# A change to a kernel

A Trainium2 kernel in Tile. Each change is traced through the code before it is run; then its result is given, and at the end why.

## The inputs

From the reference program:

~~~python
D_MODEL = 1024
BATCH = 1
SEQ = 1024
DEPTH = 1
DEC_BATCH = 1
DEC_SEQ = 64
PAST_LEN = 1024
CHUNK = 64
Q_BLOCK = 128
HEAD_DIM = 64
DIFF_HEADS = 4
SB_HEADS = 8
DIFF_WIDTH = DIFF_HEADS * 2 * HEAD_DIM
SB_WIDTH = SB_HEADS * HEAD_DIM
MIX_WIDTH = DIFF_WIDTH + SB_WIDTH
IN_WIDTH = 3 * MIX_WIDTH
D_FF = 4 * D_MODEL
EPS = 1e-6
NEG = -1e30
kernel_name = 'hymba_diff_stickbreaking_streaming_step'
_drawn_inputs = setup_inputs
def setup_inputs(seed: int = 0) -> dict:
    key = jax.random.key(seed)
    ks = jax.random.split(key, 24)
    f32 = jnp.float32
    nrm = lambda k, shape, s: jax.random.normal(k, shape, f32) * s
    gain = lambda k, shape: 1.0 + 0.1 * jax.random.normal(k, shape, f32)
    return {
        'x_prompt': nrm(ks[0], (BATCH, SEQ, D_MODEL), 1.0),
        'x_sample': nrm(ks[1], (DEC_BATCH, DEC_SEQ, D_MODEL), 1.0),
        'c_prompt': nrm(ks[2], (BATCH, D_MODEL), 1.0),
        'c_sample': nrm(ks[3], (DEC_BATCH, D_MODEL), 1.0),
        'cache_diff_k': nrm(ks[4], (DEPTH, DEC_BATCH, PAST_LEN, DIFF_HEADS, 2 * HEAD_DIM), 1.0),
        'cache_diff_v': nrm(ks[5], (DEPTH, DEC_BATCH, PAST_LEN, DIFF_HEADS, 2 * HEAD_DIM), 1.0),
        'cache_sb_k': nrm(ks[6], (DEPTH, DEC_BATCH, PAST_LEN, SB_HEADS, HEAD_DIM), 1.0),
        'cache_sb_v': nrm(ks[7], (DEPTH, DEC_BATCH, PAST_LEN, SB_HEADS, HEAD_DIM), 1.0),
        'w_ada': nrm(ks[8], (DEPTH, D_MODEL, 6 * D_MODEL), 0.2 * D_MODEL ** -0.5),
        'b_ada': nrm(ks[9], (DEPTH, 6 * D_MODEL), 0.02),
        'g_pre_mix': gain(ks[10], (DEPTH, D_MODEL)),
        'g_post_mix': gain(ks[11], (DEPTH, D_MODEL)),
        'w_in': nrm(ks[12], (DEPTH, D_MODEL, IN_WIDTH), D_MODEL ** -0.5),
        'lambda_q1': nrm(ks[13], (DEPTH, HEAD_DIM), 0.1),
        'lambda_k1': nrm(ks[14], (DEPTH, HEAD_DIM), 0.1),
        'lambda_q2': nrm(ks[15], (DEPTH, HEAD_DIM), 0.1),
        'lambda_k2': nrm(ks[16], (DEPTH, HEAD_DIM), 0.1),
        'diff_subln_g': gain(ks[17], (DEPTH, 2 * HEAD_DIM)),
        'w_out': nrm(ks[18], (DEPTH, MIX_WIDTH, D_MODEL), MIX_WIDTH ** -0.5),
        'g_pre_ffn': gain(ks[19], (DEPTH, D_MODEL)),
        'g_post_ffn': gain(ks[20], (DEPTH, D_MODEL)),
        'w_up': nrm(ks[21], (DEPTH, D_MODEL, D_FF), D_MODEL ** -0.5),
        'w_down': nrm(ks[22], (DEPTH, D_FF, D_MODEL), D_FF ** -0.5),
    }
def setup_inputs(seed=0):
    import zlib
    import numpy as np
    out = dict(_drawn_inputs(seed))
    spreads = {}
    factors = {'cache_sb_k': 8.0,
     'cache_sb_v': 5.734,
     'g_post_mix': 4.371,
     'lambda_q1': 8.0,
     'lambda_k1': 8.0,
     'lambda_q2': 8.0,
     'lambda_k2': 8.0,
     'diff_subln_g': 5.767,
     'g_pre_ffn': 3.845,
     'g_post_ffn': 4.733}
    for name, (base, spread) in spreads.items():
        noise = np.random.default_rng([zlib.crc32(name.encode()), seed]).standard_normal(out[name].shape)
        drawn = base * np.exp(spread * noise) if base else spread * noise
        out[name] = __import__('jax').numpy.asarray(drawn.astype(out[name].dtype))
    for name, factor in factors.items():
        out[name] = (out[name] * factor).astype(out[name].dtype)
    return out
~~~

## The kernel

This version passes the check below. Parts that the changes do not touch are left out, as marked.

~~~python
from contextlib import ExitStack
import numpy as np
import concourse.bass as bass
import concourse.tile as tile
from concourse import mybir
from concourse.masks import make_identity
F32 = mybir.dt.float32
F32R = mybir.dt.float32r
BF16 = mybir.dt.bfloat16
AF = mybir.ActivationFunctionType
ALU = mybir.AluOpType
P = 128
D = 1024
KT = D // P
TP = 1024
TS = 64
PAST = 1024
DFF = 4096
EPS = 1e-6
LAM_INIT = 0.2
BIG = 1e30
GRP = ((0, 384), (384, 384), (768, 320))
NTT = 9
def fr(ap):
    return ap.bitcast(F32)
def build(tc, I, O):
    nc = tc.nc
    ctx = ExitStack()
    sb = ctx.enter_context(tc.tile_pool(name="sb", bufs=1))
    pp = ctx.enter_context(tc.tile_pool(name="pp", bufs=2, space=bass.MemoryType.PSUM))
    dr = ctx.enter_context(tc.tile_pool(name="dr", bufs=1, space=bass.MemoryType.DRAM))
    at = tc.tile_pool(name="at", bufs=1)
    atp = at.__enter__()
    BUFS = dict(h=6, w=6, raw=3, qk=10, v=2, s=11)
    def big(name, tag, shape, dt=F32R):
        return sb.tile(shape, dt, tag=tag, name=name, bufs=BUFS[tag])
    def small(shape, name, tag, dt=F32, bufs=2):
        return sb.tile(shape, dt, tag=tag, name=name, bufs=bufs)
    def brief(shape, name, tag, dt=F32, bufs=2):
        return atp.tile(shape, dt, tag=tag, name=name, bufs=bufs)
    def bank(name, tag):
        return pp.tile([P, 512], F32, tag=tag, name=name)
    load = nc.sync.dma_start
    mm = nc.tensor.matmul
    def split(src, hi, lo, eh=None, el=None):
        (eh or nc.scalar.copy)(hi, src)
        (el or nc.vector).tensor_tensor(lo, src, fr(hi), ALU.subtract)
    def halves(name, n=2):
        return [big(f"{name}_{i}", "s", [P, 512], F32) for i in range(n)]
    ident = sb.tile([P, P], F32, name="ident")
    make_identity(nc, ident)
    mhalf = sb.tile([P, 1], F32, name="mhalf")
    nc.vector.memset(mhalf, -0.5)
    zero = brief([P, P], "zero", "od")
    nc.vector.memset(zero, 0.0)
    def rstd(ss, rows, name, add=EPS, inv=1.0 / D):
        r = small([P, 1], name, "rs", bufs=4)
        nc.gpsimd.tensor_scalar(r[:rows], ss, inv, add, ALU.mult, ALU.add)
        nc.gpsimd.tensor_tensor(r[:rows], r[:rows], mhalf[:rows], ALU.pow)
        return r
    def sumsq(srcs, rows, name, scratch):
        ss = small([P, 2], name, "ss", bufs=4)
        for i, (a, jk) in enumerate(zip(srcs, scratch)):
            nc.scalar.activation(jk[:rows, : a.shape[-1]], a, AF.Square, accum_out=ss[:rows, i : i + 1])
        if len(srcs) == 2:
            nc.gpsimd.tensor_tensor(ss[:rows, 0:1], ss[:rows, 0:1], ss[:rows, 1:2], ALU.add)
        return ss[:rows, 0:1]
    x_p = I["x_prompt"].rearrange("b t d -> (b t) d")
    x_s = I["x_sample"].rearrange("b t d -> (b t) d")
    def x_rows(m):
        return (x_p[m * P : (m + 1) * P, :], P) if m < 8 else (x_s, TS)
    def load_halves(tiles, src, rows):
        for i, t in enumerate(tiles):
            load(t[:rows], src[:, 512 * i : 512 * i + 512])
    def group_tiles(name):
        return [[big(f"{name}{c}{g}", "h", [P, KT, 384]) for c in "hl"] for g in range(3)]
    cs = brief([33, P], "cs", "mx", bufs=1)
    colT = sb.tile([P, 33], F32, name="colT")
    load(cs[0:8], I["g_pre_mix"].rearrange("o (k p) -> (o k) p", p=P))
# ... lines 80 to 83 left out
    sel = sb.tile([5, 2], F32, name="sel")
    load(sel, I["sel"])
    def norm_rows(xs, rows, name):
        xn = halves("xn" + name)
        r = rstd(sumsq([x[:rows] for x in xs], rows, "ss" + name, xn), rows, "rs" + name)
        for x, y in zip(xs, xn):
            nc.scalar.activation(y[:rows], x[:rows], AF.Copy, scale=r[:rows])
        return xn
    def rows_T(xn, rows, name, evac):
        for half in range(2):
            ps = bank(f"pt{name}{half}", "tr")
            for i in range(4):
                nc.tensor.transpose(ps[:, i * P : i * P + rows], xn[half][:rows, i * P : (i + 1) * P], ident[:rows, :rows])
            evac(half, ps.rearrange("p (k c) -> p k c", k=4)[:, :, :rows])
    def norm_inplace(m):
        src, rows = x_rows(m)
        if m < 3:
            xs = halves(f"x{m}")
            load_halves(xs, src, rows)
        else:
            x = big(f"x{m}", "qk" if m < 8 else "v", [P, 1024], F32)
            load(x[:rows], src)
            xs = [x[:, :512], x[:, 512:]]
        jk = [small([P, 512], f"jk{m}{i}", "ah") for i in range(2)]
        r = rstd(sumsq([x[:rows] for x in xs], rows, f"ssa{m}", jk), rows, f"rsa{m}")
        for x in xs:
            nc.gpsimd.tensor_scalar(x[:rows], x[:rows], r[:rows], None, ALU.mult)
        return xs
    xn = [norm_inplace(m) for m in range(3)]
    ps = bank("pcol", "pj")
    nc.tensor.transpose(ps[:, :33], cs, ident[:33, :33])
    nc.vector.tensor_copy(colT, ps[:, :33])
    gsub = sb.tile([P, 1], F32, name="gsub")
    nc.vector.tensor_scalar(gsub, colT[:, 16:17], 1.0 - LAM_INIT, None, ALU.mult)
    sc = sb.tile([P, KT, 2], F32, name="sc")
    cv = colT[:, 17:33].rearrange("p (j k) -> p k j", j=2)
    nc.scalar.activation(sc, cv, AF.Sigmoid)
    nc.vector.tensor_tensor(sc, sc, cv, ALU.mult)
    sc4 = sb.tile([P, KT, 4], F32R, name="sc4")
    nc.scalar.copy(sc4[:, :, 0:2], sc)
    nc.vector.tensor_tensor(sc4[:, :, 2:4], sc, fr(sc4[:, :, 0:2]), ALU.subtract)
    lam4 = small([P, 4, 64], "lam4", "ah")
    for i, n in enumerate(("lambda_q1", "lambda_k1", "lambda_q2", "lambda_k2")):
        load(lam4[:, i, :], I[n][0].partition_broadcast(P))
    nlam = sb.tile([P, 1], F32, name="nlam")
    lsum = sb.tile([P, 2], F32, name="lsum")
    for i in range(2):
        nc.vector.tensor_tensor(lam4[:, 2 * i, :], lam4[:, 2 * i, :], lam4[:, 2 * i + 1, :], ALU.mult)
        nc.scalar.activation(lam4[:, 2 * i + 1, :], lam4[:, 2 * i, :], AF.Copy, accum_out=lsum[:, i : i + 1])
    nc.scalar.activation(lsum, lsum, AF.Exp)
    nc.vector.tensor_tensor(nlam, lsum[:, 1:2], lsum[:, 0:1], ALU.subtract)
    nc.vector.tensor_scalar(nlam, nlam, -LAM_INIT, None, ALU.add)
    sgn = sb.tile([P, 1], F32, name="sgn")
    nc.vector.memset(sgn, 1.0)
    nc.vector.tensor_copy(sgn[64:128], nlam[64:128])
    gD = dr.tile([4, 5, 512], F32, name="gD")
    w_ada = I["w_ada"][0].rearrange("(k p) n -> p k n", p=P)
    def ada_rows(c0, exact, name):
        R = small([5, 512], "R" + name, "al")
        ps = bank("pa" + name, "pj")
        if exact:
            nc.vector.memset(R, 0.0)
        load(R[4:5, :], I["b_ada"][:, c0 : c0 + 512])
        for q in range(4):
            raw = big(f"ar{name}{q}", "qk" if exact else "raw", [P, 2, 512], F32)
            load(raw, w_ada[:, 2 * q : 2 * q + 2, c0 : c0 + 512])
            if exact:
                for i in range(2):
                    k = 2 * q + i
                    mm(ps[0:2, :], lhsT=sc[:, k, :], rhs=raw[:, i, :], start=(k == 0), stop=(k == 7))
            else:
                hi, lo = big(f"ah{name}{q}", "w", [P, 2, 512]), big(f"al{name}{q}", "w", [P, 2, 512])
                split(raw, hi, lo)
                for i in range(2):
                    k = 2 * q + i
                    mm(ps[0:4, :], lhsT=sc4[:, k, :], rhs=hi[:, i, :], start=(k == 0), stop=False)
                    mm(ps[0:4, :], lhsT=sc4[:, k, :], rhs=lo[:, i, :], start=False, stop=(k == 7))
                    yield 0.43
        nc.vector.tensor_copy(R[0 : 2 if exact else 4], ps[0 : 2 if exact else 4])
        return R
    def ada_cols(R, name):
        ps = bank("pc" + name, "pj")
        for i in range(4):
            mm(ps[:, 2 * i : 2 * i + 2], lhsT=R[:, i * P : (i + 1) * P], rhs=sel[:, 0:2], start=True, stop=True)
        return ps[:, 0:8].rearrange("p (k j) -> p k j", j=2)
    def modulation(first, exact, gcol, name):
        A = sb.tile([P, KT, 2], F32, name="A" + name)
        B = sb.tile([P, KT, 2], F32, name="B" + name)
        def gen():
            for half in range(2):
                ks = slice(4 * half, 4 * half + 4)
                R = yield from ada_rows(first + 512 * half, exact, f"{name}s{half}")
                nc.vector.tensor_copy(B[:, ks, :], ada_cols(R, f"{name}s{half}"))
                R = yield from ada_rows(first + D + 512 * half, exact, f"{name}g{half}")
                gb = colT[:, gcol + 4 * half : gcol + 4 * half + 4].unsqueeze(2).broadcast_to([P, 4, 2])
                nc.vector.scalar_tensor_tensor(A[:, ks, :], ada_cols(R, f"{name}g{half}"), 1.0, gb, ALU.add, ALU.mult)
        return A, B, gen()
    def gate_rows(first, name, slot):
        for half in range(2):
            R = yield from ada_rows(first + 512 * half, False, f"{name}{half}")
            load(gD[2 * slot + half], R)
    def gate(gpost, name, slot, tag):
        GG = big("G" + name, tag, [P, 2, 1024], F32)
        for j, rows in ((0, P), (1, TS)):
            load(GG[:rows, j], gpost[0].partition_broadcast(rows))
        for half in range(2):
            R = small([5, 512], f"RG{name}{half}", "al")
            load(R, gD[2 * slot + half])
            cols = slice(512 * half, 512 * half + 512)
            for j, rows in ((0, P), (1, TS)):
                ps = bank(f"pg{name}{half}{rows}", "pj")
                mm(ps[:rows, :], lhsT=sel[:, j : j + 1].broadcast_to([5, rows]), rhs=R, start=True, stop=True)
                nc.vector.tensor_tensor(GG[:rows, j, cols], ps[:rows, :], GG[:rows, j, cols], ALU.mult)
        return GG
    A1, B1, g_ = modulation(0, True, 0, "m1")
    for _ in g_:
        pass
    def split_T(xt, dst, m, rows):
        g, off = m // 3, (m % 3) * P
        for i, x in enumerate(xt):
            ks = slice(4 * i, 4 * i + 4)
            hi, lo = (a[:, ks, off : off + rows] for a in dst[g])
            split(x[:, :, :rows], hi, lo)
            if m == 8:
                nc.vector.tensor_tensor(dst[g][0][:, ks, 320:384], x[:, :, :rows], fr(hi), ALU.subtract)
    def modulated_T(xn, m, A, B, dst, name):
        rows, j = x_rows(m)[1], int(m == 8)
        xt = [a.rearrange("p (k c) -> p k c", k=4) for a in halves(f"xt{name}")]
        def evac(half, ps):
            for i in range(4):
                k = 4 * half + i
                o, a, b = xt[half][:, i, :rows], A[:, k, j : j + 1], B[:, k, j : j + 1]
                if half == 0:
                    nc.vector.tensor_scalar(o, ps[:, i], a, b, ALU.mult, ALU.add)
                else:
                    nc.scalar.activation(o, ps[:, i], AF.Identity, bias=b, scale=a)
        rows_T(xn, rows, name, evac)
        split_T(xt, dst, m, rows)
    hT = group_tiles("h1")
    for m in range(3):
        modulated_T(xn[m], m, A1, B1, hT, f"a{m}")
    w_in = I["w_in"][0].rearrange("(k p) n -> p k n", p=P)
    mixD = dr.tile([KT, P, TP + TS], F32, name="mixD")
    xD = dr.tile([NTT, P, D], F32, name="xD")
    smD = dr.tile([8, P, 2, TS], F32, name="smD")
    smV = dr.tile([8, TS, P], F32, name="smV")
    bd = atp.tile([P, 2, P], F32R, name="bd")
    for i in range(2):
        nc.scalar.copy(bd[:, i, :], zero)
    def weights(src, shape, name, tags=("w", "w"), el=None):
        raw = big(name + "r", "raw", shape, F32)
        hi, lo = big(name + "h", tags[0], shape), big(name + "l", tags[1], shape)
        load(raw, src)
        split(raw, hi, lo, el=el or nc.gpsimd)
        return hi, lo
    def dense_T(ps, w, act, g, per=1):
        n = GRP[g][1]
        (wh, wl), (hh, hl) = w, act[g]
        for k in range(KT):
            mm(ps[:, :n], lhsT=wh[:, k, :], rhs=hh[:, k, :n], start=(k == 0), stop=False)
            mm(ps[:, :n], lhsT=wh[:, k, :], rhs=hl[:, k, :n], start=False, stop=False)
            mm(ps[:, :n], lhsT=wl[:, k, :], rhs=hh[:, k, :n], start=False, stop=(k == 7))
            yield 3 * n / 2400
    def unit_cols(u):
        return (u * P, 512 + u * P, 1024 + u * P) if u < 4 else tuple(1536 + 512 * i + (u - 4) * P for i in range(3))
    def family(u):
        return (0, u * P) if u < 4 else (1, (u - 4) * P)
# ... lines 251 to 256 left out
        c0, n = GRP[g]
# ... lines 258 to 271 left out
    U = [dict() for _ in range(8)]
    def proj_weights(u, i):
        c = unit_cols(u)[i]
        return weights(w_in[:, :, c : c + P], [P, KT, P], f"w{'qkv'[i]}{u}")
    def proj_q(u, g, wq):
        c0, n = GRP[g]
        qs = -0.125 if u < 4 else 0.125
        if g == 0:
            U[u]["Q"] = [big(f"Q{u}{m}", "qk", [P, TP]) for m in range(2)]
        Q = U[u]["Q"]
        ps = bank(f"pq{u}{g}", "pj")
        yield from dense_T(ps, wq, hT, g)
        w = min(n, TP - c0)
        for m in range(2):
            r, o = slice(64 * m, 64 * m + 64), slice(64 - 64 * m, 128 - 64 * m)
            nc.scalar.mul(Q[m][r, c0 : c0 + w], ps[r, :w], qs)
            nc.vector.scalar_tensor_tensor(Q[m][o, c0 : c0 + w], ps[r, :w], qs, fr(Q[m][r, c0 : c0 + w]), ALU.mult, ALU.subtract)
        if g == 2:
            qsm = brief([P, TS], f"qsm{u}", "ms", bufs=1)
            nc.scalar.mul(qsm, ps[:, 256:320], qs)
            load(smD[u, :, 0, :], qsm)
    def proj_k(u, g, wk):
        c0, n = GRP[g]
        if g == 0:
            U[u]["Kd"] = [big(f"K{u}{m}", "qk", [P, TP]) for m in range(2)]
            U[u]["Kl"] = big(f"Kl{u}", "qk", [P, TP])
        Kd, Kl = U[u]["Kd"], U[u]["Kl"]
        ps = bank(f"pk{u}{g}", "pj")
        yield from dense_T(ps, wk, hT, g)
        w = min(n, TP - c0)
        cols = slice(c0, c0 + w)
        kf = small([P, 384], f"kf{u}{g}", "kf", bufs=2)
        nc.scalar.copy(kf[:, :n], ps[:, :n])
        for m in range(2):
            r, o = slice(64 * m, 64 * m + 64), slice(64 - 64 * m, 128 - 64 * m)
            nc.scalar.copy(Kd[m][r, cols], ps[r, :w])
            nc.scalar.copy(Kd[m][o, cols], ps[r, :w])
            nc.vector.tensor_tensor(Kl[r, cols], ps[r, :w], fr(Kd[m][r, cols]), ALU.subtract)
        if g == 2:
            load(smD[u, :, 1, :], kf[:, 256:320])
        natural(kf, u, g, kout, f"k{u}{g}")
        yield 0.33
    def proj_v(u, g, wv):
        c0, n = GRP[g]
        if g == 0:
            U[u]["V"] = big(f"V{u}", "v", [P, 8, 2, P])
        V = U[u]["V"]
        ps = bank(f"pv{u}{g}", "pj")
        yield from dense_T(ps, wv, hT, g)
        vf = small([P, 384], f"vf{u}{g}", "kf", bufs=2)
        nc.scalar.copy(vf[:, :n], ps[:, :n])
        ptv, o = natural(vf, u, g, vout, f"v{u}{g}")
        if g == 2:
            load(smV[u], o[:TS, 2])
        ms = slice(3 * g, min(3 * g + 3, 8))
        src = ptv[:, : ms.stop - ms.start]
        if u < 4:
            h_, l_ = V[:, ms, 0, :], V[:, ms, 1, :]
        else:
            q4 = V.rearrange("p m a (b d) -> p m (a b) d", b=2)
            h_, l_ = q4[:, ms, 0::3, :], q4[:, ms, 1:3, :]
            src = src.rearrange("p t (a d) -> p t a d", a=2)
        split(src, h_, l_)
        yield 0.33
    def proj(u):
        wq, wk = proj_weights(u, 0), proj_weights(u, 1)
        for g in range(3):
            yield from proj_q(u, g, wq)
        wv = proj_weights(u, 2)
        for g in range(3):
            yield from proj_k(u, g, wk)
        for g in range(3):
            yield from proj_v(u, g, wv)
    def qk(u, m, t, c0, w, name):
        S = U[u]
        ps = bank(name, "qk")
        r, qt = slice(64 * m, 64 * m + 64), slice(P * t, P * t + P)
        mm(ps[:, :w], lhsT=S["Q"][m][:, qt], rhs=S["Kd"][m][:, c0 : c0 + w], start=True, stop=False)
        mm(ps[:, :w], lhsT=S["Q"][m][r, qt], rhs=S["Kl"][r, c0 : c0 + w], start=False, stop=True)
        return ps[:, :w]
    def chunks(W):
        return [(c, min(512, W - c)) for c in range(0, W, 512)]
    def transposed(srcs, name, kr=P):
        pt = bank("pt" + name, "tr")
        for i, a in enumerate(srcs):
            nc.tensor.transpose(pt[:kr, i * P : (i + 1) * P], a, ident)
        n = len(srcs) * P
        ah, al = (small([P, 512], f"{x}{name}", x, F32R, bufs=2) for x in ("ah", "al"))
        split(pt[:kr, :n], ah[:kr, :n], al[:kr, :n])
        return ah, al
    def apply_rows(po, parts, values):
        n = sum(len(p[0]) for p in parts)
        done = 0
        pend = []
        def times(ah, al, blocks, kr):
            nonlocal done
            for i in range(len(blocks)):
                v = values(done)
                mm(po[:, 0:256], lhsT=ah[:kr, i * P : (i + 1) * P], rhs=v.rearrange("p a d -> p (a d)"), start=(done == 0), stop=False, skip_group_check=True)
                mm(po[:, 0:P], lhsT=al[:kr, i * P : (i + 1) * P], rhs=v[:, 0, :], start=False, stop=(done == n - 1), skip_group_check=True)
                done += 1
        for blocks, kr, name, pre in parts:
            if pre:
                pre()
            pend.append((*transposed(blocks, name, kr), blocks, kr))
            yield 0.11 * len(blocks)
            if len(pend) == 2:
                times(*pend.pop(0))
                yield 0.8
        yield 0.1
        while pend:
            times(*pend.pop(0))
            yield 0.8
    tables = {}
    def exp_rows(e, mn, l, name):
        for i, a in enumerate(e):
            nc.scalar.activation(a, a, AF.Exp, bias=mn, scale=-1.0, accum_out=l[:, i : i + 1])
        for i in range(1, len(e)):
            nc.vector.tensor_tensor(l[:, 0:1], l[:, 0:1], l[:, i : i + 1], ALU.add)
    def to_mix(u, od, rows, c0, mx, dst, name):
        pt = bank(f"pm{name}", "tr")
        nc.tensor.transpose(pt[:, :rows], od[:rows], ident[:rows, :rows])
        nc.scalar.activation(mx, pt[:, :rows], AF.Copy, scale=gsub)
    mixes = {}
    class Diff:
        def __init__(self, u, t):
            self.u, self.t, self.name = u, t, f"{u}_{t}"
            self.cost = 0.33 * (t + 1) + 0.8 * (1 + t // 4) + 0.1
        def score(self):
            u, t = self.u, self.t
            if t == 0:
                tables[u] = big(f"T{u}", "raw", [P, 1024], F32)
                load(tables[u], I["dist"][u])
            T = tables[u]
            ch = chunks(P * (t + 1))
            self.e, self.l = [], []
            for m in range(2):
                s = halves(f"s{self.name}{m}", len(ch))
                e = [a[:, :w] for a, (_, w) in zip(s, ch)]
                mn = brief([P, 2], f"mn{self.name}{m}", "mn", bufs=4)
                for c, (c0, w) in enumerate(ch):
                    ps = qk(u, m, t, c0, w, f"pz{self.name}{m}{c}")
                    o = 896 - P * t + c0
                    nc.vector.tensor_tensor_reduce(
                        e[c], ps, T[:, o : o + w], op0=ALU.add, op1=ALU.min,
                        scale=1.0, scalar=(3e38 if c == 0 else mn[:, c - 1 : c]), accum_out=mn[:, c : c + 1])
                    yield 0.43 * w / 512
                l = brief([P, 2], f"l{self.name}{m}", "l", bufs=6)
                exp_rows(e, mn[:, len(ch) - 1 : len(ch)], l, self.name)
                self.e.append(e)
                self.l.append(l[:, 0:1])
            cf = brief([P, 1], f"cf{self.name}", "cf", bufs=3)
            nc.vector.reciprocal(cf, self.l[1])
            nc.vector.scalar_tensor_tensor(cf, self.l[0], nlam, cf, ALU.mult, ALU.mult)
            self.cf = cf
        def apply(self):
            u, t = self.u, self.t
            V = U[u]["V"]
            self.po = po = bank(f"po{self.name}", "pv")
            parts = []
            for c, (c0, w) in enumerate(chunks(P * (t + 1))):
                e0, e1 = self.e[0][c], self.e[1][c]
                def pre(e0=e0, e1=e1):
                    nc.vector.scalar_tensor_tensor(e0, e1, self.cf, e0, ALU.mult, ALU.add)
                parts.append(([e0[:, i : i + P] for i in range(0, w, P)], P, f"{self.name}{c}", pre))
            yield from apply_rows(po, parts, lambda j: V[:, j])
            le = brief([P, 1], f"le{self.name}", "le")
            nc.gpsimd.tensor_scalar(le, self.l[0], self.l[0], EPS, ALU.mult, ALU.mult)
            od = brief([P, P], f"od{self.name}", "od")
            o1 = brief([P, P], f"o1{self.name}", "o1", bufs=1)
            nc.scalar.copy(o1, po[:, P:256])
            nc.vector.tensor_tensor(od, po[:, 0:P], o1, ALU.add)
            r = rstd(sumsq([od], P, f"ssd{self.name}", [o1]), P, f"rsd{self.name}", add=le, inv=1.0 / P)
            nc.gpsimd.tensor_scalar(od, od, r, None, ALU.mult)
            self.od = od
        def finish(self):
            u, t = self.u, self.t
            if t % 2 == 0:
                mixes[u] = brief([P, 256], f"mx{self.name}", "mx", bufs=1)
            mx = mixes[u]
            to_mix(u, self.od, P, t * P, mx[:, (t % 2) * P : (t % 2 + 1) * P], None, self.name)
            if t % 2 == 1:
                load(mixD[u, :, (t - 1) * P : (t + 1) * P], mx)
    def stick(s, kp):
        n = len(s)
        for c in reversed(range(n)):
            w = s[c].shape[-1]
            k = kp[c][:, (1 if c == 0 else 0) : w][:, ::-1]
            nc.vector.tensor_tensor_scan(k, k, k, 1.0 if c == n - 1 else kp[c + 1][:, 0:1], ALU.mult, ALU.bypass)
            nc.vector.tensor_tensor(s[c][:, : w - 1], s[c][:, : w - 1], kp[c][:, 1:w], ALU.mult)
            if c < n - 1:
                nc.gpsimd.tensor_tensor(s[c][:, w - 1 : w], s[c][:, w - 1 : w], kp[c + 1][:, 0:1], ALU.mult)
    def earlier(s, kp, n):
        for a, f in ((s, 0.0), (kp, 1.0)):
            nc.gpsimd.affine_select(a, a, pattern=[[-1, n]], compare_op=ALU.is_gt, fill=f, base=0, channel_multiplier=1)
    class Stick:
        def __init__(self, u, q, hd):
            self.u, self.q, self.hd, self.name = u, q, hd, f"{u}_{q}{hd}"
            self.cost = 0.22 * (4 * q + 3) + 0.43 * (q + 1) + 0.1
        def score(self):
            u, q, hd = self.u, self.q, self.hd
            self.w = []
            for t in (2 * q, 2 * q + 1):
                ch = chunks(P * (t + 1))
                s, kp = ([a[:, :w] for a, (_, w) in zip(halves(f"{x}{self.name}{t}", len(ch)), ch)] for x in "sk")
                for c, (c0, w) in enumerate(ch):
                    ps = qk(u, hd, t, c0, w, f"pz{self.name}{t}{c}")
                    nc.scalar.activation(s[c], ps, AF.Sigmoid)
                    nc.scalar.activation(kp[c], ps, AF.Sigmoid, scale=-1.0)
                    yield 0.43 * w / 512
                earlier(s[-1][:, -P:], kp[-1][:, -P:], P)
                stick(s, kp)
                self.w.append(s)
        def apply(self):
            u, q, hd = self.u, self.q, self.hd
            r, o = slice(64 * hd, 64 * hd + 64), slice(64 - 64 * hd, 128 - 64 * hd)
            V = U[u]["V"]
            po = bank(f"po{self.name}", "pv")
            pend = []
            def times(jp, ah, al):
                for i in range(2):
                    j = 2 * jp + i
                    v = V[:, j, hd, :]
                    lone = j == 2 * q + 1
                    out = po[:, P:256] if lone else po[:, 0:256]
                    cc = slice(256, 384) if lone else slice(256 * i, 256 * i + 256)
                    mm(out, lhsT=v, rhs=ah[:, cc], start=(j == 0), stop=False, skip_group_check=True)
                    mm(out, lhsT=v, rhs=al[:, cc], start=False, stop=lone, skip_group_check=True)
            for jp in range(q + 1):
                blocks = [(j, t) for j in (2 * jp, 2 * jp + 1) for t in range(2) if not (j == 2 * q + 1 and t == 0)]
                src = [self.w[t][j // 4][:, (j % 4) * P : (j % 4 + 1) * P] for j, t in blocks]
                pend.append((jp, *transposed(src, f"{self.name}{jp}")))
                yield 0.11 * len(src)
                if len(pend) == 2:
                    times(*pend.pop(0))
                    yield 0.43
            yield 0.1
            while pend:
                times(*pend.pop(0))
                yield 0.43
            if hd == 0:
                mixes[u] = brief([P, 256], f"mx{self.name}", "mx", bufs=1)
            mx = mixes[u]
            ot = brief([P, 256], f"ot{self.name}", "so2", bufs=1)
            nc.scalar.copy(ot[r], po[o, 0:256])
            nc.vector.tensor_tensor(mx[r], po[r, 0:256], ot[r], ALU.add)
            if hd == 1:
                load(mixD[u, :, 256 * q : 256 * q + 256], mx)
        def finish(self):
            pass
    ck = [I[n].rearrange("l b (t p) h d -> p (l b t) (h d)", p=P) for n in ("cache_diff_k", "cache_sb_k")]
    cvv = [I[n].rearrange("l b (t p) h d -> p (l b t) (h d)", p=P) for n in ("cache_diff_v", "cache_sb_v")]
    SCH = ((0, 512), (512, 512), (1024, 64))
    class Sample:
        def __init__(self, u):
            self.u, self.name, self.cost = u, f"S{u}", 6.3
        def cache(self):
# ... lines 529 to 554 left out
            V = []
# ... lines 556 to 560 left out
        def products(self, c):
            w = SCH[c][1]
            ps = bank(f"pz{self.name}{c}", "qk")
            h_, l_ = self.keys[c]
            mm(ps[:, :w], lhsT=bd[:, 0, :], rhs=h_, start=True, stop=False)
            mm(ps[:, :w], lhsT=bd[:, 0, :], rhs=l_, start=False, stop=False)
            mm(ps[:, :w], lhsT=bd[:, 1, :], rhs=h_, start=False, stop=True)
            return ps[:, :w]
        def row(self, n):
            return halves(f"{n}{self.u}") + [brief([P, TS], f"{n}t{self.u}", "stl", bufs=2)]
        def score(self):
            u = self.u
            yield from self.cache()
            if u < 4:
                T = self.row("Ts")
                for a, (c0, w) in zip(T, SCH):
                    load(a, I["dist_s"][u, :, c0 : c0 + w])
                s = self.row("ss")
                mn = brief([P, 3], f"smn{u}", "smn")
                for c in range(3):
                    nc.vector.tensor_tensor_reduce(
                        s[c], self.products(c), T[c], op0=ALU.add, op1=ALU.min,
                        scale=1.0, scalar=(3e38 if c == 0 else mn[:, c - 1 : c]), accum_out=mn[:, c : c + 1])
                    yield 0.65
                l = brief([P, 3], f"sl{u}", "sl", bufs=2)
                exp_rows(s, mn[:, 2:3], l, f"s{u}")
                nc.vector.reciprocal(l[:, 0:1], l[:, 0:1])
                nc.vector.tensor_tensor(l[:, 0:1], l[:, 0:1], sgn, ALU.mult)
                self.l = l[:, 0:1]
            else:
                s, kp = self.row("ss"), self.row("sk")
                for c in range(3):
                    ps = self.products(c)
                    nc.scalar.activation(s[c], ps, AF.Sigmoid)
                    nc.scalar.activation(kp[c], ps, AF.Sigmoid, scale=-1.0)
                    yield 0.65
                for hd in range(2):
                    r = slice(64 * hd, 64 * hd + 64)
                    earlier(s[2][r], kp[2][r], TS)
                stick(s, kp)
            self.s = s
        def apply(self):
            u, s = self.u, self.s
            po = bank(f"po{self.name}", "pv")
            parts = [([s[c][:, i * P : (i + 1) * P] for i in range(4)], P, f"{self.name}{c}", None) for c in range(2)]
            yield from apply_rows(po, parts + [([s[2]], TS, f"{self.name}2", None)], self.V)
            o2 = brief([P, 256], f"so2{u}", "so2", bufs=1)
            od = brief([P, P], f"sod{u}", "od")
            if u < 4:
                nc.vector.tensor_scalar(o2, po[:, 0:256], self.l, None, ALU.mult)
                o3 = brief([P, P], f"so3{u}", "o1", bufs=1)
                nc.vector.tensor_tensor(o3, o2[:, 0:P], o2[:, P:256], ALU.add)
                nc.scalar.copy(od[:TS], o3[64:128])
                nc.vector.tensor_tensor(od[:TS], od[:TS], o3[:TS], ALU.add)
                r = rstd(sumsq([od[:TS]], TS, f"sss{u}", [o3]), TS, f"srs{u}", inv=1.0 / P)
                nc.gpsimd.tensor_scalar(od[:TS], od[:TS], r[:TS], None, ALU.mult)
            else:
                nc.scalar.copy(o2, po[:, 0:256])
                for hd in range(2):
                    r = slice(64 * hd, 64 * hd + 64)
                    nc.vector.tensor_tensor(od[r, 0:64], o2[r, 64 * hd : 64 * hd + 64], o2[r, 128 + 64 * hd : 192 + 64 * hd], ALU.add)
            self.od = od
        def finish(self):
            u = self.u
            ms = brief([P, TS], f"ms{u}", "ms", bufs=1)
            if u < 4:
                to_mix(u, self.od, TS, TP, ms, None, self.name)
            else:
                pt = bank(f"pm{self.name}", "tr")
                nc.tensor.transpose(pt[:64, :P], self.od[:, 0:64], ident)
                nc.scalar.copy(ms[0:64], pt[0:64, 0:64])
                nc.scalar.copy(ms[64:128], pt[0:64, 64:128])
            load(mixD[u, :, TP:], ms)
    def drain(gen):
        for _ in gen:
            pass
    class Filler:
        def __init__(self):
            self.todo, self.debt = [], 0.0
        def add(self, gen, cost, name=None):
            self.todo.append([gen, cost, name])
        def left(self):
            return sum(x[1] for x in self.todo)
        def spend(self, c):
            self.debt += c
            while self.debt > 0 and self.todo:
                x = next(self.todo[0][0], None)
                if x is None:
                    self.todo.pop(0)
                else:
                    self.todo[0][1] -= x
                    self.debt -= x
            if not self.todo:
                self.debt = 0.0
        def until(self, name):
            while any(x[2] == name for x in self.todo):
                drain(self.todo.pop(0)[0])
                self.debt = 0.0
    def merge(a, b):
        a, b = iter(a), iter(b)
        while True:
            x, y = next(a, None), next(b, None)
            if x is None and y is None:
                return
            yield (x or 0.0) + (y or 0.0)
    A2, B2, mod2 = modulation(3 * D, False, 8, "m2")
    w0 = [proj_weights(0, i) for i in range(3)]
    xn += [norm_inplace(m) for m in range(3, NTT)]
    def proj0(g):
        if g:
            for m in range(3 * g, 3 * g + 3):
                modulated_T(xn[m], m, A1, B1, hT, f"a{m}")
                yield 0.9
        for f, w in zip((proj_q, proj_k, proj_v), w0):
            yield from f(0, g, w)
    fill = Filler()
    sections = []
    for u in range(4):
        sections.append([Diff(u, t) for t in range(8)])
    for u in range(4, 8):
        sections.append([Stick(u, q, hd) for q in range(4) for hd in range(2)])
    for u in range(7):
        if u != 3:
            sections[u + 1].insert(1, Sample(u))
    sections[3].append(Sample(3))
    sections[7].append(Sample(7))
    steps = [st for sec in sections for st in sec]
    need = {}
    for u in range(1, 8):
        need[sections[u][0]] = f"p{u}"
    need[sections[0][3]], need[sections[0][6]] = "p0g1", "p0g2"
    drain(proj0(0))
    fill.add(proj0(1), 14, "p0g1")
    fill.add(proj0(2), 14, "p0g2")
    drain(steps[0].score())
    prev = None
    for u, sec in enumerate(sections):
        if u < 7:
            fill.add(proj(u + 1), 36, f"p{u + 1}")
        for gen in {4: [gate_rows(2 * D, "r1", 0)], 5: [mod2], 6: [gate_rows(5 * D, "r2", 1)]}.get(u, ()):
            fill.add(gen, 8 if u != 5 else 15)
        for i, st in enumerate(sec):
            j = steps.index(st)
            nxt = steps[j + 1] if j + 1 < len(steps) else None
            if nxt in need:
                fill.until(need[nxt])
            main = sum(x.cost for x in sec[i:]) - (sec[-1].cost if u < 7 else 0)
            ratio = fill.left() / max(main, 1.0)
            for c in merge(st.apply(), nxt.score() if nxt is not None else ()):
                fill.spend(c * ratio)
                if prev is not None:
                    prev.finish()
                    prev = None
            if prev is not None:
                prev.finish()
            prev = st
    for x in fill.todo:
        drain(x[0])
    prev.finish()
    wo = []
    w_out = I["w_out"][0].rearrange("(k p) n -> p k n", p=P)
    for k in range(KT):
        wo.append(weights(w_out[:, k, :], [P, 1024], f"wo{k}", ("w", "w") if k < 3 else ("qk", "qk")))
    mT = group_tiles("m")
    for g, (c0, n) in enumerate(GRP):
        hi, lo = mT[g]
        for k in range(KT):
            st = big(f"mst{g}{k}", "s", [P, 512], F32)
            load(st[:, :n], mixD[k, :, c0 : c0 + n])
            split(st[:, :n], hi[:, k, :n], lo[:, k, :n])
            if g == 2:
                nc.vector.tensor_tensor(hi[:, k, 320:384], st[:, 256:320], fr(hi[:, k, 256:320]), ALU.subtract)
    GG1 = gate(I["g_post_mix"], "g1", 0, "v")
    def post(name, src2, rows, G, res, out):
        jk = [small([P, 512], f"jk{i}{name}", "ah") for i in range(2)]
        r = rstd(sumsq(src2, rows, "ss" + name, jk), rows, "rs" + name)
        for i in range(2):
            cols = slice(512 * i, 512 * i + 512)
            nc.vector.scalar_tensor_tensor(out[i][:rows], src2[i], r[:rows], G[:rows, cols], ALU.mult, ALU.mult)
            nc.vector.tensor_tensor(out[i][:rows], out[i][:rows], res[i][:rows], ALU.add)
    h2 = [None] * 3
    pend = []
    def tail_T(m, xn):
        g = m // 3
        if h2[g] is None:
            h2[g] = [big(f"h2{c}{g}", "h", [P, KT, 384]) for c in "hl"]
        modulated_T(xn, m, A2, B2, h2, f"b{m}")
    for m in range(NTT):
        g, off = m // 3, (m % 3) * P
        hi, lo = mT[g]
        src, rows = x_rows(m)
# ... lines 752 to 780 left out
    ffp = ctx.enter_context(tc.tile_pool(name="ff", bufs=1))
    acc = [big(f"acc{m}", "qk", [P, 1024], F32) for m in range(NTT)]
    NB = DFF // 256
# ... lines 784 to 797 left out
    def split_weights(src, shape, name, pool, tag, bufs, el):
        raw = big(name + "r", "raw", shape, F32)
        hi, lo = (pool.tile(shape, F32R, tag=tag, name=name + x, bufs=bufs) for x in "hl")
        load(raw, src)
        split(raw, hi, lo, el=el)
        return hi, lo
    def up_weights(b, i):
        pool, tag, bufs = (sb, "w", BUFS["w"]) if i else (ffp, "w2", 2)
        return split_weights(w_up[:, :, (2 * b + i) * P : (2 * b + i + 1) * P], [P, KT, P], f"wu{b}{i}", pool, tag, bufs, nc.vector)
    def down_weights(b, i, spare=False):
        pool, tag, bufs = (ffp, "w2", 2) if spare else (sb, "w", BUFS["w"])
        return split_weights(w_dn[:, 2 * b + i, :], [P, 1024], f"wd{b}{i}", pool, tag, bufs, nc.vector if i else nc.gpsimd)
    def up(b, i, g, wu, hid):
        n = GRP[g][1]
        rh, rl = hid[g]
        ps = bank(f"pu{b}{g}{i}", "pj")
        drain(dense_T(ps, wu, h2, g))
        sq = small([P, 384], f"sq{b}{g}{i}", "kf")
        nc.scalar.activation(sq[:, :n], ps[:, :n], AF.Relu)
        nc.vector.tensor_tensor(sq[:, :n], sq[:, :n], sq[:, :n], ALU.mult)
        split(sq[:, :n], rh[i][:, :n], rl[i][:, :n])
        if g == 2:
            nc.vector.tensor_tensor(rh[i][:, 320:384], sq[:, 256:320], fr(rh[i][:, 256:320]), ALU.subtract)
# ... lines 821 to 837 left out
    y_s = O["y_sample"].rearrange("b t d -> (b t) d")
    def finish(m, G):
        rows = P if m < 8 else TS
        a = [acc[m][:, :512], acc[m][:, 512:]]
        if m == 8:
            a2 = halves("ya")
            for i in range(2):
                nc.scalar.copy(a2[i][:TS], a[i][64:128])
                nc.vector.tensor_tensor(a[i][:TS], a[i][:TS], a2[i][:TS], ALU.add)
        x = halves(f"xf{m}")
        load_halves(x, xD[m, :rows, :], rows)
        post(f"f{m}", [h[:rows] for h in a], rows, G, x, a)
        load(y_p[m * P : (m + 1) * P, :] if m < 8 else y_s, acc[m][:rows])
# ... lines 851 to 876 left out
_INS = [
# ... lines 878 to 881 left out
_OUTS = [
# ... lines 883 to 897 left out
    sel = np.zeros((5, 2), np.float32)
    sel[[0, 2, 4], 0] = 1
    sel[[1, 3, 4], 1] = 1
    return {"dist": dist.astype(np.float32), "dist_s": dist_s.astype(np.float32), "sel": sel}
def kernel(**inputs):
# ... lines 903 to 905 left out
    arrays, I, O = {}, {}, {}
    given = {n: np.ascontiguousarray(inputs[n]) for n in _INS}
    given.update(constants())
    for name, a in given.items():
        arrays[f"in_{name}"] = a
        I[name] = nc.dram_tensor(f"in_{name}", a.shape, mybir.dt.from_np(a.dtype), kind="ExternalInput").ap()
    for name, shape in _OUTS:
        O[name] = nc.dram_tensor(f"out_{name}", shape, F32, kind="ExternalOutput").ap()
# ... lines 914 to 918 left out
~~~

## The check

Each version is built for the chip and then run in the instruction-level simulator with its race detector on. The run must end, and the outputs must be finite and agree with the reference within bounds. A version can fail by a data race, a semaphore race, a deadlock, NaN or inf, wrong values, a read of memory that it has not written, or a refusal by the build. The simulator fills memory that was never written with NaN and refuses most reads of bytes that still belong to an earlier tile. Tile gives a tile its slot at its first write; tiles of one tag take their slots in the order in which the code first writes them, while other ready work may be reordered; a deadlock over slots is found when the kernel is built. The race detector takes semaphore waits and drains, with what follows from them, as order. Queue order serves between TensorE's matmuls and transposes, except in the row-tile case below; on another engine it does not order a compute instruction's write after an earlier compute instruction's read, whatever the distance. It also counts as data races, when nothing orders them, two engines on one PSUM bank and 32-partition quadrant, reads included; two matmuls from different row tiles of one tiling mode into one bank and quadrant; and two Pool instructions in which different Q7 cores both read or both write the same 16 partitions, the cores being counted from each operand's start partition. A wait on an engine's compute instruction covers its earlier compute instructions. Most reads of SBUF or PSUM bytes last written under another tensor's name are refused, padding included.

## Change 1, to the kernel above

~~~diff
--- before.py
+++ after.py
@@ -51,7 +51,7 @@
     make_identity(nc, ident)
     mhalf = sb.tile([P, 1], F32, name="mhalf")
     nc.vector.memset(mhalf, -0.5)
-    zero = brief([P, P], "zero", "od")
+    zero = brief([P, P], "zero", "od", bufs=1)
     nc.vector.memset(zero, 0.0)
     def rstd(ss, rows, name, add=EPS, inv=1.0 / D):
         r = small([P, 1], name, "rs", bufs=4)
@@ -136,63 +136,63 @@
     sgn = sb.tile([P, 1], F32, name="sgn")
     nc.vector.memset(sgn, 1.0)
     nc.vector.tensor_copy(sgn[64:128], nlam[64:128])
-    gD = dr.tile([4, 5, 512], F32, name="gD")
+    gD = dr.tile([2, 4, 5, 256], F32, name="gD")
     w_ada = I["w_ada"][0].rearrange("(k p) n -> p k n", p=P)
     def ada_rows(c0, exact, name):
-        R = small([5, 512], "R" + name, "al")
+        R = brief([5, 256], "R" + name, "R", bufs=1)
         ps = bank("pa" + name, "pj")
         if exact:
             nc.vector.memset(R, 0.0)
-        load(R[4:5, :], I["b_ada"][:, c0 : c0 + 512])
-        for q in range(4):
-            raw = big(f"ar{name}{q}", "qk" if exact else "raw", [P, 2, 512], F32)
-            load(raw, w_ada[:, 2 * q : 2 * q + 2, c0 : c0 + 512])
+        load(R[4:5, :], I["b_ada"][:, c0 : c0 + 256])
+        for q in range(2):
+            raw = big(f"ar{name}{q}", "qk" if exact else "raw", [P, 4, 256], F32)
+            load(raw, w_ada[:, 4 * q : 4 * q + 4, c0 : c0 + 256])
             if exact:
-                for i in range(2):
-                    k = 2 * q + i
-                    mm(ps[0:2, :], lhsT=sc[:, k, :], rhs=raw[:, i, :], start=(k == 0), stop=(k == 7))
+                for i in range(4):
+                    k = 4 * q + i
+                    mm(ps[0:2, :256], lhsT=sc[:, k, :], rhs=raw[:, i, :], start=(k == 0), stop=(k == 7))
             else:
-                hi, lo = big(f"ah{name}{q}", "w", [P, 2, 512]), big(f"al{name}{q}", "w", [P, 2, 512])
+                hi, lo = big(f"ah{name}{q}", "w", [P, 4, 256]), big(f"al{name}{q}", "w", [P, 4, 256])
                 split(raw, hi, lo)
-                for i in range(2):
-                    k = 2 * q + i
-                    mm(ps[0:4, :], lhsT=sc4[:, k, :], rhs=hi[:, i, :], start=(k == 0), stop=False)
-                    mm(ps[0:4, :], lhsT=sc4[:, k, :], rhs=lo[:, i, :], start=False, stop=(k == 7))
-                    yield 0.43
-        nc.vector.tensor_copy(R[0 : 2 if exact else 4], ps[0 : 2 if exact else 4])
+                for i in range(4):
+                    k = 4 * q + i
+                    mm(ps[0:4, :256], lhsT=sc4[:, k, :], rhs=hi[:, i, :], start=(k == 0), stop=False)
+                    mm(ps[0:4, :256], lhsT=sc4[:, k, :], rhs=lo[:, i, :], start=False, stop=(k == 7))
+                    yield 0.22
+        nc.vector.tensor_copy(R[0 : 2 if exact else 4], ps[0 : 2 if exact else 4, :256])
         return R
     def ada_cols(R, name):
         ps = bank("pc" + name, "pj")
-        for i in range(4):
+        for i in range(2):
             mm(ps[:, 2 * i : 2 * i + 2], lhsT=R[:, i * P : (i + 1) * P], rhs=sel[:, 0:2], start=True, stop=True)
-        return ps[:, 0:8].rearrange("p (k j) -> p k j", j=2)
+        return ps[:, 0:4].rearrange("p (k j) -> p k j", j=2)
     def modulation(first, exact, gcol, name):
         A = sb.tile([P, KT, 2], F32, name="A" + name)
         B = sb.tile([P, KT, 2], F32, name="B" + name)
         def gen():
-            for half in range(2):
-                ks = slice(4 * half, 4 * half + 4)
-                R = yield from ada_rows(first + 512 * half, exact, f"{name}s{half}")
-                nc.vector.tensor_copy(B[:, ks, :], ada_cols(R, f"{name}s{half}"))
-                R = yield from ada_rows(first + D + 512 * half, exact, f"{name}g{half}")
-                gb = colT[:, gcol + 4 * half : gcol + 4 * half + 4].unsqueeze(2).broadcast_to([P, 4, 2])
-                nc.vector.scalar_tensor_tensor(A[:, ks, :], ada_cols(R, f"{name}g{half}"), 1.0, gb, ALU.add, ALU.mult)
+            for q in range(4):
+                ks = slice(2 * q, 2 * q + 2)
+                R = yield from ada_rows(first + 256 * q, exact, f"{name}s{q}")
+                nc.vector.tensor_copy(B[:, ks, :], ada_cols(R, f"{name}s{q}"))
+                R = yield from ada_rows(first + D + 256 * q, exact, f"{name}g{q}")
+                gb = colT[:, gcol + 2 * q : gcol + 2 * q + 2].unsqueeze(2).broadcast_to([P, 2, 2])
+                nc.vector.scalar_tensor_tensor(A[:, ks, :], ada_cols(R, f"{name}g{q}"), 1.0, gb, ALU.add, ALU.mult)
         return A, B, gen()
     def gate_rows(first, name, slot):
-        for half in range(2):
-            R = yield from ada_rows(first + 512 * half, False, f"{name}{half}")
-            load(gD[2 * slot + half], R)
+        for q in range(4):
+            R = yield from ada_rows(first + 256 * q, False, f"{name}{q}")
+            load(gD[slot, q], R)
     def gate(gpost, name, slot, tag):
         GG = big("G" + name, tag, [P, 2, 1024], F32)
         for j, rows in ((0, P), (1, TS)):
             load(GG[:rows, j], gpost[0].partition_broadcast(rows))
         for half in range(2):
-            R = small([5, 512], f"RG{name}{half}", "al")
-            load(R, gD[2 * slot + half])
+            R = small([5, 2, 256], f"RG{name}{half}", "al")
+            load(R, gD[slot, 2 * half : 2 * half + 2].rearrange("q r c -> r q c"))
             cols = slice(512 * half, 512 * half + 512)
             for j, rows in ((0, P), (1, TS)):
                 ps = bank(f"pg{name}{half}{rows}", "pj")
-                mm(ps[:rows, :], lhsT=sel[:, j : j + 1].broadcast_to([5, rows]), rhs=R, start=True, stop=True)
+                mm(ps[:rows, :], lhsT=sel[:, j : j + 1].broadcast_to([5, rows]), rhs=R.rearrange("r q c -> r (q c)"), start=True, stop=True)
                 nc.vector.tensor_tensor(GG[:rows, j, cols], ps[:rows, :], GG[:rows, j, cols], ALU.mult)
         return GG
     A1, B1, g_ = modulation(0, True, 0, "m1")
@@ -333,15 +333,16 @@
             src = src.rearrange("p t (a d) -> p t a d", a=2)
         split(src, h_, l_)
         yield 0.33
-    def proj(u):
-        wq, wk = proj_weights(u, 0), proj_weights(u, 1)
-        for g in range(3):
-            yield from proj_q(u, g, wq)
-        wv = proj_weights(u, 2)
-        for g in range(3):
-            yield from proj_k(u, g, wk)
-        for g in range(3):
-            yield from proj_v(u, g, wv)
+    PW = {}
+    def proj(u, g):
+        if u == 0 and g:
+            for m in range(3 * g, 3 * g + 3):
+                modulated_T(xn[m], m, A1, B1, hT, f"a{m}")
+                yield 0.9
+        for i, f in enumerate((proj_q, proj_k, proj_v)):
+            if g == 0 and (u, i) not in PW:
+                PW[u, i] = proj_weights(u, i)
+            yield from f(u, g, PW[u, i])
     def qk(u, m, t, c0, w, name):
         S = U[u]
         ps = bank(name, "qk")
@@ -416,7 +417,7 @@
                         e[c], ps, T[:, o : o + w], op0=ALU.add, op1=ALU.min,
                         scale=1.0, scalar=(3e38 if c == 0 else mn[:, c - 1 : c]), accum_out=mn[:, c : c + 1])
                     yield 0.43 * w / 512
-                l = brief([P, 2], f"l{self.name}{m}", "l", bufs=6)
+                l = brief([P, 2], f"l{self.name}{m}", "l", bufs=5)
                 exp_rows(e, mn[:, len(ch) - 1 : len(ch)], l, self.name)
                 self.e.append(e)
                 self.l.append(l[:, 0:1])
@@ -435,9 +436,9 @@
                     nc.vector.scalar_tensor_tensor(e0, e1, self.cf, e0, ALU.mult, ALU.add)
                 parts.append(([e0[:, i : i + P] for i in range(0, w, P)], P, f"{self.name}{c}", pre))
             yield from apply_rows(po, parts, lambda j: V[:, j])
-            le = brief([P, 1], f"le{self.name}", "le")
+            le = brief([P, 1], f"le{self.name}", "le", bufs=1)
             nc.gpsimd.tensor_scalar(le, self.l[0], self.l[0], EPS, ALU.mult, ALU.mult)
-            od = brief([P, P], f"od{self.name}", "od")
+            od = brief([P, P], f"od{self.name}", "od", bufs=1)
             o1 = brief([P, P], f"o1{self.name}", "o1", bufs=1)
             nc.scalar.copy(o1, po[:, P:256])
             nc.vector.tensor_tensor(od, po[:, 0:P], o1, ALU.add)
@@ -605,7 +606,7 @@
             parts = [([s[c][:, i * P : (i + 1) * P] for i in range(4)], P, f"{self.name}{c}", None) for c in range(2)]
             yield from apply_rows(po, parts + [([s[2]], TS, f"{self.name}2", None)], self.V)
             o2 = brief([P, 256], f"so2{u}", "so2", bufs=1)
-            od = brief([P, P], f"sod{u}", "od")
+            od = brief([P, P], f"sod{u}", "od", bufs=1)
             if u < 4:
                 nc.vector.tensor_scalar(o2, po[:, 0:256], self.l, None, ALU.mult)
                 o3 = brief([P, P], f"so3{u}", "o1", bufs=1)
@@ -652,6 +653,13 @@
                     self.debt -= x
             if not self.todo:
                 self.debt = 0.0
+        def cost_to(self, name):
+            c = 0.0
+            for x in self.todo:
+                c += x[1]
+                if x[2] == name:
+                    return c
+            return 0.0
         def until(self, name):
             while any(x[2] == name for x in self.todo):
                 drain(self.todo.pop(0)[0])
@@ -664,15 +672,9 @@
                 return
             yield (x or 0.0) + (y or 0.0)
     A2, B2, mod2 = modulation(3 * D, False, 8, "m2")
-    w0 = [proj_weights(0, i) for i in range(3)]
+    for i in range(3):
+        PW[0, i] = proj_weights(0, i)
     xn += [norm_inplace(m) for m in range(3, NTT)]
-    def proj0(g):
-        if g:
-            for m in range(3 * g, 3 * g + 3):
-                modulated_T(xn[m], m, A1, B1, hT, f"a{m}")
-                yield 0.9
-        for f, w in zip((proj_q, proj_k, proj_v), w0):
-            yield from f(0, g, w)
     fill = Filler()
     sections = []
     for u in range(4):
@@ -685,35 +687,36 @@
     sections[3].append(Sample(3))
     sections[7].append(Sample(7))
     steps = [st for sec in sections for st in sec]
-    need = {}
-    for u in range(1, 8):
-        need[sections[u][0]] = f"p{u}"
-    need[sections[0][3]], need[sections[0][6]] = "p0g1", "p0g2"
-    drain(proj0(0))
-    fill.add(proj0(1), 14, "p0g1")
-    fill.add(proj0(2), 14, "p0g2")
+    need = []
+    for u in range(8):
+        sec = [st for st in sections[u] if not isinstance(st, Sample)]
+        for st, g in zip((sec[0], sec[3], sec[6]) if u < 4 else (sec[0], sec[2], sec[6]), range(3)):
+            need.append((steps.index(st), (u, g)))
+    cost = [st.cost for st in steps]
+    drain(proj(0, 0))
+    others = {4: [(gate_rows(2 * D, "r1", 0), 8)], 5: [(mod2, 15)], 6: [(gate_rows(5 * D, "r2", 1), 8)]}
+    for u in range(8):
+        for g in range(3):
+            if u + g:
+                fill.add(proj(u, g), 12, (u, g))
+        for gen, c in others.get(u, ()):
+            fill.add(gen, c)
     drain(steps[0].score())
     prev = None
-    for u, sec in enumerate(sections):
-        if u < 7:
-            fill.add(proj(u + 1), 36, f"p{u + 1}")
-        for gen in {4: [gate_rows(2 * D, "r1", 0)], 5: [mod2], 6: [gate_rows(5 * D, "r2", 1)]}.get(u, ()):
-            fill.add(gen, 8 if u != 5 else 15)
-        for i, st in enumerate(sec):
-            j = steps.index(st)
-            nxt = steps[j + 1] if j + 1 < len(steps) else None
-            if nxt in need:
-                fill.until(need[nxt])
-            main = sum(x.cost for x in sec[i:]) - (sec[-1].cost if u < 7 else 0)
-            ratio = fill.left() / max(main, 1.0)
-            for c in merge(st.apply(), nxt.score() if nxt is not None else ()):
-                fill.spend(c * ratio)
-                if prev is not None:
-                    prev.finish()
-                    prev = None
+    for j, st in enumerate(steps):
+        nxt = steps[j + 1] if j + 1 < len(steps) else None
+        for i, mark in need:
+            if i == j + 1:
+                fill.until(mark)
+        ratio = max([fill.cost_to(mark) / sum(cost[j : i - 1]) for i, mark in need if i > j + 1 and sum(cost[j : i - 1]) > 0] + [0.0])
+        for c in merge(st.apply(), nxt.score() if nxt is not None else ()):
+            fill.spend(c * ratio)
             if prev is not None:
                 prev.finish()
-            prev = st
+                prev = None
+        if prev is not None:
+            prev.finish()
+        prev = st
     for x in fill.todo:
         drain(x[0])
     prev.finish()
~~~

### Trace

1. Hunks in order.
 - `zero`: tag "od", now `bufs=1`.
 - Modulation: `gD` becomes [2,4,5,256]. `R` becomes a [5,256] tile in pool `at`, tag "R", one slot. `ada_rows` works on 256 columns, with raw/hi/lo [P,4,256]. `ada_cols` makes two matmuls. `modulation` and `gate_rows` loop over four quarters. `gate` reads two quarters into [5,2,256], tag "al".
 - `proj(u, g)` replaces `proj(u)` and `proj0`. Weights are kept in `PW`, tag "w".
 - `l`: 6 slots to 5. `le`: 2 to 1. `od` and `sod`: 2 to 1.
 - `cost_to` is added, `w0`/`proj0` are removed, and the main loop gets `need` as a list of (step index, (u, g)).

2. `ada_rows` sizes. [P,4,256] F32 is 4096 B, as [P,2,512] was, so "qk", "raw" and "w" keep their slot size. q=0 gives k=0..3 and q=1 gives k=4..7; start at k=0, stop at k=7. The copy reads `ps[0:4, :256]`, exactly what the matmuls wrote. On the exact path the memset covers five rows, the load fills row 4, and the copy fills rows 0 and 1. On the other path rows 0..3 come from the copy and row 4 from the load. No row of `R` is read unwritten.

3. `ada_cols`. R has 256 columns, i=0,1 cover 0..255, and outputs are columns 0:2 and 2:4 of the bank. `ps[:, 0:4]` becomes (p,2,2), matching `B[:, 2q:2q+2, :]` and `gb` [P,2,2]. Each output starts with start=True. As the Trainium skill's PSUM page states, that clears bits and not data, so the second start does not harm the first result. Four q give k 0..7, so all of A and B is written.

4. gD. Slot 0 and slot 1 each get q=0..3 stored as [5,256]. For half=1, `gD[slot, 2:4]` rearranged to [5,2,256] equals R's shape, and flattened it is 512 columns, columns 512..1023 of the gate. `sel` rows 0,2,4 and 1,3,4 still sum hi, lo and bias. Correct values.

5. Can tag "R" with one slot lock up? The next R's first write is the load (or memset). The last readers of the old R are the `ada_cols` matmuls or the store `load(gD[slot, q], R)`, issued before the next `ada_rows` call. `Filler.spend` runs only `todo[0]`, so two `ada_rows` never interleave. It cannot.

6. "od" with one slot. A step writes `od` after the last yield of `apply`; it is read in `finish` by the transpose. In the loop, `prev.finish()` runs after the first yield of the next merge, and the next `apply` yields many times before its own `od`. Order in code: od(n) written, od(n) transposed, od(n+1) written. `zero` is read by the two `bd` copies during setup. Closed. `le` is written and read within one `apply` tail, with no yield between.

7. "l" with five slots. Live at once: l0 of the applying step (needed by `le`), plus l0 and l1 of the step being scored; l1 of the applying step ended with `cf`. Three of five.

8. Space. `at` gains 1024 B for R and loses 512 (od), 32 (l) and 32 (le): +448 B. The visible sum of "sb" is h 73728, w 24576, raw 12288, qk 40960, v 16384, s 22528, ah+al 8192, kf 3072, rs+ss 256, ident 512, other singles about 800: 203296. The old `at` sum is about 5984 (od 1024, o1 512, mx 1024, so2 1024, bd 1024, stl 512, ms 256, the rest about 608). Together 209280, now 209728, of about 212992. `natural` and `cache` are left out and may hold more tiles (two [P,3,128] outputs would take 3072, leaving about 192). The total cannot be completed; on printed lines it fits.

9. `proj` order of reads and writes. Unit 0: `PW[0, i]` exists, so `(u, i) not in PW` skips a second load; `modulated_T` runs for m=3..5 at g=1 and 6..8 at g=2 before `dense_T` reads those `hT` groups. Units 1..7 load weights at g=0 and use the same pair at g=1,2.

10. Tag "w" holds six slots: three pairs live from (u,0) to (u,2). The next user in code is (u+1,0) or a gate/mod2 generator, queued after (u,2). `ada_rows` takes four w slots per call, sequentially. Does anything else take "w" in between? `Sample.cache` is partly left out; printed Sample lines take no "w" tile. No printed line takes a seventh slot.

11. Are columns ready before scoring? Diff t=3 reads columns up to 511 (g=1), t=6 reads 768.. (g=2); the marks are sec[3] and sec[6]. Stick q=1 reads t=3 (g=1): sec[2]. q=2 reads t=4,5, up to 767: g=1 still. q=3 is sec[6]. `until(mark)` runs at j=i-1, before `nxt.score()`. Sample(u) sits in section u+1, or at the end of sections 3 and 7, after (u,2), so `smD` and `smV` are written. V rows j ≤ t are covered likewise.

12. Can the filler run so far ahead that (u+1,0) claims "qk" or "v" slots of unit u-1 before its last `apply`? Unit tiles: 5 qk + 1 v, two units fit 10 and 2. (u+1,0) lies behind (u,1) and (u,2), 24 units of work. At section 1, the first-mark rate is 12/(1.23+6.3+1.56)=1.3, the second 24/16.6=1.45, the third 36/24.2=1.48: the pace reaches (u+1,0) about at its own mark. During the last step of section u-1 (cost 4.34) the filler spends about 4 to 6 units, short of (u+1,0). In section 0 the rate is 12/2.79=4.3 for (0,1), then falls. No overrun.

13. Initial slots. x3..x7 hold five "qk", x8 one "v"; proj(0,0) takes five and one. (1,0) needs x3..x7 and x8, whose last readers are in (0,1) and (0,2), earlier in the queue. Tag "s" at j=4: t4 four, t5 four, `xt` two: ten of eleven.

14. End of loop. Past the last mark the list is empty and `[0.0]` keeps `max` legal. (7,2) is the last queue entry and has a mark, so gates and mod2 are drained before it, while `at` is open. `R` is not used by `gate`.

15. Weighing. The riskiest new access is the weights' long hold of all six "w" slots, closed by the single-file `todo[0]` queue and by (u,2) preceding each other taker. Next is the 448 B growth, not fully countable. No printed line yields a race, unwritten read or wrong index. The forecast is a pass, with a slot deadlock or lack of space through an unseen line as the remaining doubt.

Verdict before the run: it passes the check (chance of passing: 77 in 100).

### Result

The version passed the check.

## Why change 1 passed

A near version deadlocked:

~~~text
DeadlockException: Deadlock detected!
Tile ahr100_5370 (needed by I-5372, InstTensorCopy from kernel.py::46) is waiting for a slot of tag 'w' of pool 'sb' (bufs=6); all of that tag's slots are held by wk5h_5126, wk5l_5127, wq5h_4997, wq5l_4998, wv5h_5246, wv5l_5247.
Tile arr103_5446 (needed by I-5447, InstDMACopy from kernel.py::149) is waiting for a slot of tag 'raw' of pool 'sb' (bufs=3); all of that tag's slots are held by arr100_5368, arr101_5400, arr102_5423.
Tile pt4_212_5564 (needed by I-5565, InstMatmult from kernel.py::358) is waiting for a slot of tag 'tr' of pool 'pp' (bufs=2); all of that tag's slots are held by pt4_210_5478, pt4_211_5506.
[cut]
~~~

From that version to this one (the hunks that bear on the fault; 6 others are left out):

~~~diff
--- before.py
+++ after.py
@@ -700,7 +700,6 @@
             if u + g:
                 fill.add(proj(u, g), 12, (u, g))
-            if g == 0:
-                for gen, c in others.get(u - 1, ()):
-                    fill.add(gen, c)
+        for gen, c in others.get(u, ()):
+            fill.add(gen, c)
     drain(steps[0].score())
     prev = None
~~~

Weights for a unit now fill all six "w" slots from `proj(u, 0)` to `proj(u, 2)`, because `PW` keeps three hi/lo pairs and `proj_q`, `proj_k` and `proj_v` run for every g. `ada_rows` also asks for "w" tiles. `Filler.spend` runs only `todo[0]`, so the queue order is the order of first writes. Here `for gen, c in others.get(u, ())` stands after the g loop, so a generator starts only after `proj(u, 2)`, the last reader of those pairs.

The near version added `others.get(u - 1, ())` under `if g == 0`, between `proj(5, 0)` and `proj(5, 1)`. Its message says so: `ahr100` waits for tag 'w' (bufs=6), held by the wq5, wk5 and wv5 pairs. Their remaining readers are in `proj(5, 1)` and `proj(5, 2)`, the last in `proj(5, 2)`, queued behind `ar`/`ah` work of "r1". Those projections also write "pj" banks, whose turn comes after the bank of `ada_rows`. The waits on 'raw' and 'tr' likely follow from this.

Tiles of one tag are first written in code order, and a slot is freed only after its readers: that rule decides the case, shown by the message. The older passing kernel queued the projection of each of units 1 to 7 as one generator, with the gates behind it.

On a chip. No chip run of this version is shown, and a pass in the simulator leaves that open.

The trace in hindsight. The forecast was right. Step 10 decided it: three pairs live from (u,0) to (u,2), with the gate and `mod2` generators "queued after (u,2)". Step 12 is too high at the upper end of "the filler spends about 4 to 6 units" for the cost 4.34 step. `Diff(0, 7)` yields 2.58 in `apply`, plus about 0.22 from the next `score`, times the largest ratio. With the queue untouched past (1,0), that is 247/179.58 = 1.38, set by the mark (7,0) because `cost_to` also counts the gates and `mod2`: about 3.8 units. For `Diff(2, 7)` the largest ratio is about 1.36, about 3.8 units. Its conclusion, that this stays short of (u+1,0), stands. Steps 8 and 10 rested partly on left-out lines (`natural`, `cache`). The pass settles both doubts: the space fits, and no unseen line causes a seventh "w" slot to deadlock.

To carry over. When a change keeps weights alive across pieces of a work queue, count the slots of their tag and check that no other taker of that tag is queued between the first piece and the last reader.
